# A change to a kernel

A Trainium2 kernel in Tile for eight cores. Each change is traced through the code before it is run; then its result is given, and at the end why.

## The inputs

From the reference program:

~~~python
D_MODEL = 1024
BATCH = 1
SEQ = 128
DEPTH = 2
DEC_BATCH = 1
DEC_SEQ = 512
PAST_LEN = 128
GRID_W = 64
MIX_WIDTH = D_MODEL
A_WIDTH = MIX_WIDTH // 2
A_HEADS = 4
A_DV = A_WIDTH // A_HEADS
A_DK = A_DV
QK = A_HEADS * A_DK
CONV_K = 3
DELTA_CHUNK = 64
B_WIDTH = MIX_WIDTH // 4
B_GROUPS = 4
B_GC = B_WIDTH // B_GROUPS
SGU_CHUNK = 128
C_WIDTH = MIX_WIDTH - A_WIDTH - B_WIDTH
POOL_WINDOWS = (2, 4, 8, 16)
C_GC = C_WIDTH // len(POOL_WINDOWS)
IN_SPLITS = (QK, QK, A_WIDTH, A_WIDTH, 2 * A_HEADS, 2 * A_HEADS, B_WIDTH, B_WIDTH, C_WIDTH)
IN_COLS = sum(IN_SPLITS)
FF_HIDDEN = ((8 * D_MODEL // 3 + 255) // 256) * 256
N_MOD = 6
EPS = 1e-6
kernel_name = 'hybrid_delta_sgu_pool_dit_step'
_first_inputs = setup_float32
_narrow_inputs = setup_float32
~~~

The reference program's inputs, by name, type and shape, before any split over the cores:

~~~text
x_prompt: bfloat16 [1, 128, 1024]
x_sample: bfloat16 [1, 512, 1024]
state_delta: bfloat16 [1, 2, 2, 4, 128, 128]
c: bfloat16 [1, 1024]
c_ctx: bfloat16 [1024]
w_in: bfloat16 [2, 1024, 2832]
conv_w: bfloat16 [2, 3, 1536]
a_log: bfloat16 [2, 2, 4]
dt_bias: bfloat16 [2, 2, 4]
delta_norm_g: bfloat16 [2, 128]
sgu_norm_g: bfloat16 [2, 256]
w_spatial: bfloat16 [2, 4, 128, 128]
b_spatial: bfloat16 [2, 4, 128]
w_pool: bfloat16 [2, 4, 64, 64]
pool_scale: bfloat16 [2, 256]
w_out: bfloat16 [2, 1024, 1024]
norm1_g: bfloat16 [2, 1024]
norm2_g: bfloat16 [2, 1024]
w_mod: bfloat16 [2, 1024, 6144]
b_mod: bfloat16 [2, 6144]
w_gu: bfloat16 [2, 1024, 5632]
w_down: bfloat16 [2, 2816, 1024]
norm_f: bfloat16 [1024]
~~~

## The kernel

This version passes the check below. Parts that the changes do not touch are left out, as marked.

~~~python
import numpy as np
import ml_dtypes
from concourse import mybir, bass
BF = mybir.dt.bfloat16
F32 = mybir.dt.float32
AF = mybir.ActivationFunctionType
ALU = mybir.AluOpType
AX = mybir.AxisListType
GRP = [list(range(8))]
# ... lines 10 to 15 stand in the diff
    hd = ("core_a", "core_b")
    return {
        "x_prompt": (None, a8, None),
        "x_sample": (None, a8, None),
        "state_delta": (None, None, "hbm", hd, None, None),
        "w_down": (None, a8, None),
        "w_spatial": (None, hd, None, None),
        "b_spatial": (None, hd, None),
        "w_pool": (None, hd, None, "hbm"),
        "norm1_g": (None, a8),
        "norm2_g": (None, a8),
        "pool_scale": (None, a8),
        "sgu_norm_g": (None, a8),
        "a_log": (None, "hbm", hd),
        "dt_bias": (None, "hbm", hd),
    }
def _consts():
    i = np.arange(128)
    tri0 = (i[:, None] <= i[None]).astype(np.float64)
    cols = [tri0, (1 - tri0) * NEG]
    cols.append(-1.0 * ((i[:, None] // 2 == i[None] // 2) & (i[:, None] % 2 == 0) & (i[None] % 2 == 1)))
    for l in range(1, 7):
        b = 1 << l
        sel = [c for c in range(128) if (c // b) % 2 == 0]
        cols.append(-1.0 * ((i[:, None] // (2 * b) == i[None, sel] // (2 * b)) & ((i[:, None] // b) % 2 == 1)))
    cdir = np.concatenate(cols, axis=1).astype(ml_dtypes.bfloat16)
    ident = np.eye(128).astype(ml_dtypes.bfloat16)
    pool = np.zeros((4, 128, 256))
    for g, win in enumerate((2, 4, 8, 16)):
        for which, seg in enumerate((64, 128)):
            for t in range(128):
                s0 = (t // seg) * seg
                p = t - s0
                lo = min(max(p - win // 2, 0), seg)
                hi = min(max(p + win - win // 2, 0), seg)
                pool[g, s0 + lo:s0 + hi, which * 128 + t] += 1.0 / (hi - lo)
# ... lines 52 to 59 left out
def kernel(tc, ins, outs):
    nc = tc.nc
    V, A, G, T, SP = nc.vector, nc.scalar, nc.gpsimd, nc.tensor, nc.sync
# ... lines 63 to 75 left out
    with ExitStack() as es:
        P = es.enter_context(tc.sbuf_pool(name="persist", bufs=1))
        W2 = es.enter_context(tc.sbuf_pool(name="work", bufs=2))
        W1 = es.enter_context(tc.sbuf_pool(name="work1", bufs=1))
# ... lines 80 to 82 left out
        def big(nm):
            return PB.tile([128, 1024], F32, name=nm, tag="big")
        def sm(nm):
            return PS.tile([128, 512], F32, name=nm, tag="sm")
        def pt(shape, dt, nm, tag=None):
            return P.tile(shape, dt, name=nm, tag=tag or nm)
# ... lines 89 to 96 left out
        I = Iw[:]
# ... lines 98 to 103 left out
        poolm = pt([128, 256], BF, "poolm")
        per = pt([128, 4], F32, "per")
        pec = pt([128, 256], F32, "pec")
        dm = pt([128, 2], F32, "dm")
# ... lines 108 to 117 left out
        def act(*a, **kw):
            return chained(lambda: A.activation(*a, **kw))
# ... lines 120 to 127 left out
        def expset():
            chained(lambda: A.preload_act_table_set("natural_log_exp_and_others"))
        def siluset():
            chained(lambda: A.preload_act_table_set("silu_and_others"))
        SP.dma_start(out=stA[0:8, :], in_=ins["c"][0].rearrange("(a b) -> a b", b=128))
        SP.dma_start(out=stA[8:16, :], in_=ins["c_ctx"][:].rearrange("(a b) -> a b", b=128))
        A.dma_start(out=Iw[:], in_=id_d[:, :])
        A.dma_start(out=xl[0:64, :], in_=ins["x_sample"][0])
        A.dma_start(out=xl[64:80, :], in_=ins["x_prompt"][0])
        A.dma_start(out=pec[:], in_=col_d[:, :])
# ... lines 138 to 146 left out
        G.dma_start(out=stA[28:30, :], in_=ins["norm1_g"][:, :])
        G.dma_start(out=stA[30:32, :], in_=ins["norm2_g"][:, :])
# ... lines 149 to 155 left out
        SP.dma_start(out=dm[:], in_=dir_d[ds(hf, 1), :, :].rearrange("a p n -> (a p) n"))
        JJ = pt([128, 2, 128], BF, "JJ")
        G.dma_start(out=cd[:], in_=cdir_d[:, :])
        G.dma_start(out=adt[:, 0:2], in_=ins["a_log"][:, :, :].flatten().partition_broadcast(128))
        G.dma_start(out=adt[:, 2:4], in_=ins["dt_bias"][:, :, :].flatten().partition_broadcast(128))
        G.dma_start(out=stB[0:8, :], in_=ins["norm_f"][:].rearrange("(a b) -> a b", b=128))
        G.dma_start(out=stB[26:28, :], in_=ins["delta_norm_g"][:, :])
        G.dma_start(out=stB[28:30, 32:64], in_=ins["pool_scale"][:, :])
        G.dma_start(out=stB[28:30, 96:128], in_=ins["pool_scale"][:, :])
        G.dma_start(out=stB[30:32, :], in_=ins["b_spatial"][:, 0, :])
# ... lines 166 to 168 left out
        V.memset(epc[:], EPS)
        epo = pt([128, 1], F32, "epo")
        V.memset(epo[:], EPS * EPS * 128)
# ... lines 172 to 187 left out
        SP.dma_start(out=poolm[:], in_=pool_d[ds(hh, 1), :, :].rearrange("a p n -> (a p) n"))
        def xchg(o, i, **kw):
            xchgs([(o, i)], **kw)
        def xchgs(pairs, **kw):
            with tc.collective(replica_groups=GRP, shared_outs=[o for o, _ in pairs], sems=1) as cc:
# ... lines 193 to 196 left out
                cc.wait_inc(recv, inc, acquire=[o for o, _ in pairs])
        def xchgs_each(items):
            with tc.collective(replica_groups=GRP, shared_outs=[o for o, _, _ in items], sems=len(items)) as cc:
                incs = [cc.remote_dma_broadcast_einops(o, i, remote_sem=cc.sems[n], **kw) for n, (o, i, kw) in enumerate(items)]
                for n, (o, _, _) in enumerate(items):
                    cc.wait_inc(cc.sems[n], incs[n], acquire=[o])
        def pair(nm):
            return big(nm)
        def blk(ps, f):
            o = (f // 4) * 512 + (f % 4) * 80
            return ps[:, o:o + 80]
# ... lines 208 to 227 left out
        pm = sm("pm0")
# ... lines 229 to 267 left out
        def send(nm, hh_):
            XA = [(pt([128, 4, 512], BF, f"XS{i}{nm}", f"XS{i}"), pt([128, 4, 128], BF, f"XP{i}{nm}", f"XP{i}")) for i in range(2)]
            aps = [[t[:] for t in x] for x in XA]
            with tc.collective(replica_groups=GRP, shared_outs=aps[0] + aps[1], sems=2) as cc:
                incs = []
                for i in range(2):
                    incs.append(sum(cc.remote_dma_broadcast_einops(r8k(XA[i][j]), hh_[i][j][:], remote_sem=cc.sems[i], repeat="R p k f -> S p k R f") for j in range(2)))
# ... lines 275 to 278 left out
        def warm(dep):
            pwm = sm("pwm")
# ... lines 281 to 284 left out
        zer = pt([128, 512], BF, "zer")
# ... lines 286 to 303 left out
        def r8(ap):
            return ap.rearrange("p (r n) -> p r n", r=8)
        def proj(ps, w, c0, c1, XA_, ks=range(8)):
# ... lines 307 to 313 left out
        ep = pt([128, 8, 3, 80], BF, "ep")
        ysd = pt([128, 5, 128], BF, "ysd")
        V.memset(ysd[:], 0.0)
        stp = pt([128, 2, 128], BF, "stp")
# ... lines 318 to 332 left out
        pv = pt([128, 32], F32, "pv")
        V.tensor_copy(pv[:], pst2[:, 0:32])
        ea = pt([128, 2], F32, "ea")
# ... lines 336 to 375 left out
        G.dma_start(out=sng[:], in_=ins["sgu_norm_g"][:, :].flatten().partition_broadcast(128))
        G.dma_start(out=wsp[:], in_=ins["w_spatial"][:, 0].rearrange("l t s -> t l s"))
        G.dma_start(out=wpl[:], in_=ins["w_pool"][:, 0].rearrange("l c d -> c l d"))
        G.dma_start(out=s0[:], in_=ins["state_delta"][0, :, 0, 0].rearrange("l k e -> k l e"))
        def load_wo(l):
# ... lines 381 to 385 left out
            for d_ in range(2):
                for i_, r0 in enumerate((512, 768)):
                    o_ = d_ * 64 + i_ * 32
                    SP.dma_start(out=b_[o_:o_ + 32], in_=wov[r0:r0 + 256, :].rearrange("(h d p) n -> d p h n", d=2, p=32)[d_])
            SP.dma_start(out=a_[:], in_=wov[0:512, :].rearrange("(r p) n -> p r n", p=128))
            return a_, b_
        def load_ff(l):
            gv = ins["w_gu"][l].rearrange("(k p) n -> p k n", p=128)
            g_ = pt([128, 8, 704], BF, f"wg{l}", "wg")
            d_ = pt([128, 3, 1024], BF, f"wd{l}", "wd")
            after(g_[:, 0, 0:1])
            after(g_[:, 0, 352:353])
            after(d_[:, 0, 0:1])
            after(d_[0:96, 2, 0:1])
            SP.dma_start(out=g_[:, :, 0:352], in_=gv[:, :, ds(pid * 352, 352)])
            SP.dma_start(out=g_[:, :, 352:704], in_=gv[:, :, ds(2816 + pid * 352, 352)])
            SP.dma_start(out=d_[:, 0:2, :], in_=ins["w_down"][l][0:256, :].rearrange("(k p) n -> p k n", p=128))
            SP.dma_start(out=d_[0:96, 2, :], in_=ins["w_down"][l][256:352, :])
            return g_, d_
        def late_consts():
            diags(1)
            sgh = pt([128, 64], F32, "sgh")
            V.tensor_scalar(sgh[:], sng[:], 0.5, None, ALU.mult)
            bsh = pt([128, 2], F32, "bsh")
            V.tensor_scalar(bsh[:], pv[:, 30:32], 0.5, None, ALU.mult)
            pws = sm("pws")
            for l in range(2):
                T.matmul(pws[:, l * 128:(l + 1) * 128], lhsT=wsp[:, l, :], rhs=I, start=True, stop=True)
            wsT = pt([128, 2, 128], BF, "wsT")
            V.tensor_copy(wsT[:], pws[:, 0:256].rearrange("p (l n) -> p l n", l=2))
            wp2 = pt([64, 2, 128], BF, "wp2")
            V.memset(wp2[:], 0.0)
            for d_ in range(2):
                V.tensor_scalar(wp2[:, :, d_ * 64 + 32:d_ * 64 + 64], wpl[:], dm[0:64, d_:d_ + 1], None, ALU.mult)
            return sgh, bsh, wsT, wp2
# ... lines 421 to 426 left out
        GR = ((0, 3), (3, 5))
        a2a = dict(rearrange="R p S f -> S p R f")
        gather = dict(repeat="R p f -> S p R f")
        def mods(l, pm, o):
            modmm(pm, o * 2, slabs[l * 4 + o])
        def mods_out(l, pm):
            n, b0 = (4, 0) if l == 0 else (6, 4)
            m = pt([128, n, 2], F32, f"ml{l}")
            V.tensor_tensor(m[:], pm[:, 0:2 * n].rearrange("p (a s) -> p a s", s=2), mb_[:, b0:b0 + n].unsqueeze(2).to_broadcast([128, n, 2]), ALU.add)
            V.tensor_tensor(m[:], m[:], mg_[:, b0:b0 + n].unsqueeze(2).to_broadcast([128, n, 2]), ALU.mult)
            ML_ = pt([128, 8, 2 * n], F32, f"ML{l}")
            return ML_[:], m[:].rearrange("p a b -> p (a b)"), gather
# ... lines 439 to 441 left out
        def mixer_body(l, w, gw, XA_):
            def u5(ap):
                return ap.rearrange("p (u n) -> p u n", n=128)
            qts = {}
            def sel_a(c, ps, parts=(0, 1)):
                if c not in qts:
                    qts[c] = W2.tile([128, 640], BF, name="qt", tag="qt")
                for i in parts:
                    o, n = ((0, 512), (512, 128))[i]
                    A.activation(qts[c][:, o:o + n], ps[:, o:o + n], AF.Identity, scale=dm[:, 0:1])
            def sel_v(c, ps, parts=(0, 1)):
                for i in parts:
                    if i == 0:
                        V.scalar_tensor_tensor(qf[c][:, 1:513], ps[:, 511::-1], dm[:, 1:2], qts[c][:, 0:512], ALU.mult, ALU.add)
                    else:
                        V.scalar_tensor_tensor(qf[c][:, 515:643], ps[:, 639:511:-1], dm[:, 1:2], qts[c][:, 512:640], ALU.mult, ALU.add)
            def conv_feat(c, pc, tps=range(3)):
                for tp_ in tps:
                    D = dg[:, l * 9 + c * 3 + tp_, :]
                    T.matmul(pc[:, 0:512], lhsT=D, rhs=qf[c][:, tp_:tp_ + 512], start=(tp_ == 0), stop=(tp_ == 2))
                    T.matmul(pc[:, 512:640], lhsT=D, rhs=qf[c][:, 514 + tp_:514 + tp_ + 128], start=(tp_ == 0), stop=(tp_ == 2))
# ... lines 463 to 467 left out
            def pj(ps, c, k0, k1):
                proj(ps, w, c * 128, c * 128 + 128, XA_, range(k0, k1))
# ... lines 470 to 473 left out
            def tok(t, k0, k1):
                if k0 == 0:
                    ptm_[t] = sm("ptm")
                for k in range(k0, k1):
                    T.matmul(ptm_[t][:, 0:160], lhsT=lhx(t, k), rhs=w[:, k, 528:688], start=(k == 0), stop=(k == 7))
            def tok_out(t, eng):
                if eng is A:
                    A.copy(tm[:, t, :], ptm_[t][:, 0:160])
                else:
                    V.tensor_copy(tm[:, t, :], ptm_[t][:, 0:160])
            psk = big("psk")
            pj(psk, 1, 0, 8)
            sel_a(1, psk, (0,))
            sel_v(1, psk, (0,))
            sel_a(1, psk, (1,))
            pgt = sm("pgt")
# ... lines 490 to 493 left out
            V.tensor_tensor(gt[:], pgt[:, 0:10].rearrange("p (t g) -> p g t", g=2), dtb[:, l, :].unsqueeze(2).to_broadcast([128, 2, 5]), ALU.add)
            ab = W2.tile([128, 2, 5], F32, name="ab", tag="ab")
            V.scalar_tensor_tensor(ab[:], gt[:], -1.0, gt[:], ALU.mult, ALU.max)
            sel_v(1, psk, (1,))
            act(ab[:], ab[:], AF.Exp, scale=-1.0)
            act(ab[:], ab[:], AF.Ln, bias=1.0)
            siluset()
            psq = big("psq")
            pj(psq, 0, 0, 5)
            V.scalar_tensor_tensor(ab[:], gt[:], 0.0, ab[:], ALU.max, ALU.add)
            V.tensor_tensor(ab[:], ab[:], cfc[:, l, :].unsqueeze(2).to_broadcast([128, 2, 5]), ALU.mult)
# ... lines 505 to 507 left out
            pc = big("pcf")
            conv_feat(1, pc)
            kc = pt([128, 640], BF, "kc")
            act(kc[:], pc[:, 0:640], AF.Silu)
            expset()
            pj(psq, 0, 5, 8)
            hlv = hl_[:].rearrange("p h c t -> p (h c) t")
            pgf = sm("pgf")
# ... lines 516 to 525 left out
            V.tensor_tensor(lb[:, 0], lb[:, 0], lb[:, 1], ALU.add)
            pgc = sm("pgc")
# ... lines 528 to 533 left out
            ex = W2.tile([128, 3, 5], F32, name="ex", tag="ex")
            V.tensor_tensor(ex[:, 1, :], gcs[:, 1], gcs[:, 0], ALU.subtract)
            pE = big("pE")
            for u0, nu in ((0, 4), (4, 1)):
                T.matmul(u5(pE[:, u0 * 128:(u0 + nu) * 128]), lhsT=I, rhs=mneg.unsqueeze(1).to_broadcast([128, nu, 128]), start=True, stop=False)
                for u in range(u0, u0 + nu):
                    for hl in range(2):
                        T.matmul(pE[:, u * 128:(u + 1) * 128], lhsT=ghl[:, hl, u:u + 1].to_broadcast([128, 128]), rhs=tri, start=False,
                                 stop=(hl == 1 and u == u0 + nu - 1))
            sqk = W1.tile([128, 640], BF, name="sqk", tag="sqk")
            V.tensor_tensor(sqk[:], kc[:], kc[:], ALU.mult)
            qraw = W1.tile([128, 640], BF, name="qraw", tag="qraw")
            V.tensor_copy(qraw[:], psq[:, 0:640])
            pn = sm("pn")
            for t in range(5):
                T.matmul(pn[:, t:t + 1], lhsT=sqk[:, t * 128:(t + 1) * 128], rhs=ones[:, 0:1], start=True, stop=True)
            pG = sm("pG")
            for u in range(4):
                for hl in range(2):
                    T.matmul(pG[:, u * 128:(u + 1) * 128], lhsT=ghl[:, hl, u:u + 1].to_broadcast([128, 128]), rhs=tri, start=(hl == 0), stop=(hl == 1))
            pkk = big("pkk")
            for t in range(5):
                ks = kc[:, t * 128:(t + 1) * 128]
                T.matmul(pkk[:, t * 128:(t + 1) * 128], lhsT=ks, rhs=ks, start=True, stop=True)
            lnn = W2.tile([128, 5], F32, name="lnn", tag="lnn")
            lcj = W2.tile([128, 2, 5], F32, name="lcj", tag="lcj")
            act(lnn[:], pn[:, 0:5], AF.Ln, bias=epc[:, 0:1])
            eg = pt([128, 512], BF, "eg")
            act(eg[:], pG[:], AF.Exp)
            tok(0, 0, 8)
            V.tensor_tensor(lcj[:, 0], lb[:, 0, :], lnn[:], ALU.subtract)
            V.tensor_tensor(lcj[:, 1], lcj[:, 0], gcs[:, 0], ALU.subtract)
            V.tensor_tensor(ex[:, 1, :], ex[:, 1, :], lcj[:, 0], ALU.add)
            tok_out(0, V)
            tok(1, 0, 8)
            dec = pt([128, 5, 128], BF, "dec")
            for t in range(5):
                act(dec[:, t, :], pE[:, t * 128:(t + 1) * 128], AF.Exp, bias=lcj[:, 1, t:t + 1])
            act(ex[:, 0, :], gcs[:, 0], AF.Exp)
            act(ex[:, 1, :], ex[:, 1, :], AF.Exp)
            act(ex[:, 2, :], gcs[:, 1], AF.Exp)
            rn0 = W2.tile([128, 5], F32, name="rn0", tag="rn0")
            act(rn0[:], lnn[:], AF.Exp, scale=0.5)
            siluset()
            X = pt([128, 5, 128], BF, "X")
            U = pt([128, 5, 128], BF, "U")
            TT = pt([128, 5, 128], BF, "TT")
# ... lines 581 to 604 stand in the diff
            G.tensor_tensor(kd[:], ktm[:], ex[:, 1, :].unsqueeze(2).to_broadcast([128, 5, 128]), ALU.mult)
            for o, n, f0, f1 in ((1, 512, 511, None), (515, 128, 639, 511)):
                q0 = W1.tile([128, n], BF, name=f"q0{n}", tag=f"q0{n}")
                G.tensor_scalar(q0[:], qraw[:, o - 1 if n == 512 else 512:640 if n == 128 else 512], dm[:, 0:1], None, ALU.mult)
                q1 = W1.tile([128, n], BF, name=f"q1{n}", tag=f"q1{n}")
                G.tensor_scalar(q1[:], qraw[:, f0:f1:-1], dm[:, 1:2], None, ALU.mult)
                G.tensor_tensor(qf[0][:, o:o + n], q0[:], q1[:], ALU.add)
            res = {}
            g1 = W1.tile([128, 5, 96], F32, name="g1", tag="g1")
            th = W1.tile([128, 5, 96], F32, name="th", tag="th")
            gl = pt([128, 5, 96], F32, "gl")
            gx = tm[:, :, 0:96]
            vn = W1.tile([128, 5, 32], BF, name="vn", tag="vn")
            vtm0 = pt([128, 5, 128], BF, "vtm0")
            vtm = pt([128, 5, 128], BF, "vtm")
            Am = pt([128, 3, 128], BF, "Am")
            def v_conv(t):
                if t == 0:
                    res["pcv"] = big("pcv")
                conv_tok(2, res["pcv"], t)
            def v_silu():
                act(vtm0[:], u5(res["pcv"][:, 0:640]), AF.Silu)
                G.tensor_tensor(vtm[:], vtm0[:], rn0[:].unsqueeze(2).to_broadcast([128, 5, 128]), ALU.mult)
            def gelu_sq():
                A.activation(g1[:], gx, AF.Square, scale=0.044715 ** 0.5)
            def gelu_arg():
                V.scalar_tensor_tensor(g1[:], g1[:], 1.0, gx, ALU.add, ALU.mult)
            def gelu_tanh():
# ... lines 633 to 638 stand in the diff
            def sgu_norm():
                rv = W2.tile([128, 5], F32, name="rv", tag="rv")
                V.tensor_reduce(rv[:], res["s2"][:], axis=AX.X, op=ALU.add)
                V.tensor_scalar(rv[:], rv[:], 1.0 / 64, 4 * EPS, ALU.mult, ALU.add)
# ... lines 643 to 670 stand in the diff
            def hcs(tl, b, sel, u0, u1):
                return tl[:, u0:u1].rearrange("p u (g two b) -> p u g two b", two=2, b=b)[:, :, :, sel, :]
            def hc1(tl, u, b, sel):
                return tl[:, u, :].rearrange("p (g two b) -> p g two b", two=2, b=b)[:, :, sel, :]
            for lv in range(1, 7):
# ... lines 676 to 707 stand in the diff
            pw = sm("pw")
            for t in range(4):
# ... lines 710 to 755 stand in the diff
                if i < 3:
# ... lines 757 to 834 stand in the diff
            for t in range(5):
# ... lines 836 to 841 stand in the diff
            if l == 0:
                items.append(mitem)
            else:
# ... lines 845 to 850 stand in the diff
            if l == 1:
                for l_ in range(2):
                    for d_ in range(2):
                        SP.dma_start(out=outs[2][0, l_, d_].rearrange("h k e -> k h e"),
                                     in_=sta[:].rearrange("p (h d) f -> p h d f", d=2)[:, :, d_, l_ * 128:(l_ + 1) * 128])
            eav = EA[:].rearrange("p (h d) n -> p h d n", d=2)
            oav = OA[:].rearrange("p (h d) n -> p h d n", d=2)
            po = sm("po")
            os_ = W1.tile([128, 4, 80], BF, name="os", tag="os")
            V.tensor_tensor(os_[:], oav[:, :, 0, :], oav[:, :, 1, :], ALU.add)
            so = W1.tile([128, 4, 80], BF, name="so", tag="so")
            A.activation(so[:], os_[:], AF.Square)
            T.matmul(po[:, 0:320], lhsT=ones[:], rhs=so[:].rearrange("p h n -> p (h n)"), start=True, stop=False, skip_group_check=True)
            T.matmul(po[:, 0:320].rearrange("p (h n) -> p h n", h=4), lhsT=ones[:], rhs=eav[:, :, 0, 160:240], start=False, stop=True, skip_group_check=True)
            eb = W1.tile([128, 4, 80], BF, name="eb", tag="eb")
            V.tensor_tensor(eb[:], eav[:, :, 0, 80:160], eav[:, :, 1, 80:160], ALU.add)
            ro = W1.tile([128, 4, 80], F32, name="ro", tag="ro")
            act(ro[:], po[:, 0:320].rearrange("p (h n) -> p h n", h=4), AF.Ln, bias=epo[:, 0:1], scale=1.0 / 128)
            act(ro[:], ro[:], AF.Exp, scale=-0.5)
            og = W1.tile([128, 4, 80], F32, name="og", tag="og")
            V.tensor_tensor(og[:], os_[:], eav[:, :, 0, 0:80], ALU.mult)
            yh = W1.tile([128, 4, 80], BF, name="yh", tag="yh")
            V.tensor_tensor(yh[:], og[:], ro[:], ALU.mult)
            pmx = pair("pmx")
            for f in range(8):
                for h_ in range(4):
                    T.matmul(blk(pmx, f), lhsT=wo[1][:, h_, f * 128:(f + 1) * 128], rhs=eb[:, h_, :], start=(f % 4 == 0 and h_ == 0), stop=True, skip_group_check=True)
            for f in range(8):
                for h_ in range(4):
                    acc(blk(pmx, f), wo[0][:, h_, f * 128:(f + 1) * 128], yh[:, h_, :])
            add_x(gcol, [half(pmx, 0), half(pmx, 1)])
        def ffn(XA_, wgd_, gc):
            g_, d_ = wgd_
            acts = []
            for j, (c0, n) in enumerate(((0, 128), (128, 128), (256, 96))):
                pg = big("pg")
                pu = big("pu")
# ... lines 888 to 895 left out
                act(sg[0:n, :], pg[0:n, 0:640], AF.Silu)
                ac = pt([128, 640], BF, f"ac{j}")
                V.tensor_tensor(ac[0:n, :], pu[0:n, 0:640], sg[0:n, :], ALU.mult)
                acts.append((ac, n))
            expset()
            drs = []
            for h_ in range(2):
                dp = pt([128, 8, 320], BF, f"dp{h_}")
                for q_ in range(4):
                    f = h_ * 4 + q_
                    pdn = big("pdn")
                    for k, (ac, n) in enumerate(acts):
                        T.matmul(pdn[:, 0:512], lhsT=d_[0:n, k, f * 128:(f + 1) * 128], rhs=ac[0:n, 0:512], start=(k == 0), stop=(k == 2))
                        T.matmul(pdn[:, 512:640], lhsT=d_[0:n, k, f * 128:(f + 1) * 128], rhs=ac[0:n, 512:640], start=(k == 0), stop=(k == 2))
                    o0 = q_ * 80
                    if q_ % 2 == 0:
                        A.activation(dp[:, :, o0:o0 + 64], r8(pdn[:, 0:512]), AF.Identity, scale=gc[:, f, 0:1])
                        V.tensor_scalar(dp[:, :, o0 + 64:o0 + 80], r8(pdn[:, 512:640]), gc[:, f, 1:2], None, ALU.mult)
                    else:
                        V.tensor_scalar(dp[:, :, o0:o0 + 64], r8(pdn[:, 0:512]), gc[:, f, 0:1], None, ALU.mult)
                        A.activation(dp[:, :, o0 + 64:o0 + 80], r8(pdn[:, 512:640]), AF.Identity, scale=gc[:, f, 1:2])
                dr = pt([128, 8, 320], BF, f"dr{h_}", f"XS{h_}")
                xchg(dr[:], dp[:], rearrange="R p S f -> S p R f")
                drs.append(dr)
            psu = pair("psu")
            for h_ in range(2):
                for R_ in range(8):
                    T.matmul(psu[:, h_ * 512:h_ * 512 + 320], lhsT=I, rhs=drs[h_][:, R_, :], start=(R_ == 0), stop=(R_ == 7))
            for h_ in range(2):
                s_ = slice(h_ * 4, h_ * 4 + 4)
                V.tensor_tensor(xf[:, s_, :], xf[:, s_, :], half(psu, h_), ALU.add)
        MLs = [None, None]
        late = None
        for l in range(2):
            if l == 0:
                late = late_consts()
# ... lines 932 to 936 left out
            if l == 0:
                G.tensor_copy(gate[:], XA[1][1][:, 0, 0:1])
# ... lines 939 to 945 left out
            if l == 0:
                pm = sm("pm2")
                for o_ in range(6):
                    mods(1, pm, o_)
                mitem = mods_out(1, pm)
                xchgs_each([mitem])
                MLs[1] = mitem[0]
            ffn(XA, wgd, M[:, :, o + 4:o + 6])
            if l == 0:
# ... lines 955 to 957 left out
                G.tensor_copy(gate[:], XA[1][1][:, 0, 0:1])
                wgd = load_ff(1)
        xa = W1.tile([128, 8, 80], BF, name="xb", tag="xb")
        for h_ in range(2):
            k_ = slice(h_ * 4, h_ * 4 + 4)
            V.tensor_tensor(xa[:, k_], xf[:, k_], pv[:, h_ * 4:h_ * 4 + 4].unsqueeze(2).to_broadcast([128, 4, 80]), ALU.mult)
        sq = W1.tile([128, 8, 80], BF, name="sqx", tag="sqx")
        for h_ in range(2):
            A.activation(sq[:, h_ * 4:h_ * 4 + 4, :], xf[:, h_ * 4:h_ * 4 + 4, :], AF.Square)
        pss = sm("pssf")
# ... lines 968 to 970 left out
        act(rt[:], pss[0:80, 0:1], AF.Ln, bias=epc[0:80, 0:1], scale=1.0 / 1024)
        act(rt[:], rt[:], AF.Exp, scale=-0.5)
        yts, YAs = [], []
        pxt = big("pxt")
        for h_ in range(2):
            for q_ in range(4):
                T.matmul(pxt[0:80, h_ * 512 + q_ * 128:h_ * 512 + (q_ + 1) * 128], lhsT=xa[:, h_ * 4 + q_, :], rhs=I, start=True, stop=True)
            yt = W2.tile([80, 512], BF, name="yt", tag="yt")
            if h_ == 0:
                A.activation(yt[:], pxt[0:80, 0:512], AF.Identity, scale=rt[:, 0:1])
            else:
                V.tensor_scalar(yt[:], pxt[0:80, 512:1024], rt[:, 0:1], None, ALU.mult)
            yts.append(yt)
            YAs.append(pt([80, 8, 512], BF, f"YA{h_}", ("woA", "woB")[h_]))
        xchgs_each([(YAs[h_][:], yts[h_][:], dict(repeat="R p f -> S p R f")) for h_ in range(2)])
        for h_ in range(2):
            SP.dma_start(out=outs[1][0][:, h_ * 512:(h_ + 1) * 512].rearrange("(r p) f -> p r f", p=64), in_=YAs[h_][0:64])
            A.dma_start(out=outs[0][0][:, h_ * 512:(h_ + 1) * 512].rearrange("(r p) f -> p r f", p=16), in_=YAs[h_][64:80])
~~~

## The check

Each version is built for the chip and then run in the instruction-level simulator with its race detector on. The run must end, and the outputs must be finite and agree with the reference within bounds. A version can fail by a data race, a semaphore race, a deadlock, NaN or inf, wrong values, a read of memory that it has not written, or a refusal by the build. The simulator fills memory that was never written with NaN and refuses most reads of bytes that still belong to an earlier tile. Tile gives a tile its slot at its first write; tiles of one tag take their slots in the order in which the code first writes them, while other ready work may be reordered; a deadlock over slots is found when the kernel is built.

## Change 1, to the kernel above

~~~diff
--- before.py
+++ after.py
@@ -10,6 +10,7 @@
 EPS = 1e-6
 NEG = -30000.0
 NSLAB = 10
+NMID = 6
 NWARM = 8
 def input_shard_spec():
     a8 = ("core_a", "core_b", "hbm")
@@ -581,24 +582,29 @@
             tA = [big("tA"), big("tB")]
             for u0, u1 in GR:
                 V.tensor_tensor(U[:, u0:u1], u5(pkk[:, u0 * 128:u1 * 128]), dec[:, u0:u1], ALU.mult)
+            tok(2, 0, 8)
+            tok_out(1, V)
             for u0, u1 in GR:
                 V.tensor_tensor(X[:, u0:u1], U[:, u0:u1], nm1.unsqueeze(1).to_broadcast([128, u1 - u0, 128]), ALU.mult)
-            tok(2, 0, 8)
+            tok(3, 0, 8)
             for g, (u0, u1) in enumerate(GR):
                 for t in range(u0, u1):
                     o = tA[g][:, (t - u0) * 128:(t - u0 + 1) * 128]
                     T.matmul(o, lhsT=X[:, t, :], rhs=I, start=True, stop=False)
                     T.matmul(o, lhsT=I, rhs=I, start=False, stop=True)
+            tok_out(2, A)
             for g, (u0, u1) in enumerate(GR):
                 V.tensor_copy(TT[:, u0:u1], u5(tA[g][:, 0:(u1 - u0) * 128]))
+            tok(4, 0, 8)
+            for g, (u0, u1) in enumerate(GR):
                 V.tensor_tensor(X[:, u0:u1], X[:, u0:u1], I.unsqueeze(1).to_broadcast([128, u1 - u0, 128]), ALU.add)
+            tok_out(3, A)
+            tok_out(4, A)
             pkT = big("pkT")
             for t in range(5):
                 T.matmul(pkT[:, t * 128:(t + 1) * 128], lhsT=kc[:, t * 128:(t + 1) * 128], rhs=I, start=True, stop=True)
             ktm = pt([128, 5, 128], BF, "ktm")
             A.copy(ktm[:], u5(pkT[:, 0:640]))
-            tok_out(1, A)
-            tok_out(2, A)
             Kt = pt([128, 4, 128], BF, "Kt")
             kd = pt([128, 5, 128], BF, "kd")
             G.tensor_tensor(Kt[:], ktm[:, 0:4, :], ex[:, 0, 0:4].unsqueeze(2).to_broadcast([128, 4, 128]), ALU.mult)
@@ -633,6 +639,7 @@
                 act(th[:], g1[:], AF.Tanh, scale=0.7978845608028654)
             def gelu_out():
                 V.scalar_tensor_tensor(gl[:], th[:], 1.0, gx, ALU.add, ALU.mult)
+            def s_sq():
                 s2 = W1.tile([128, 5, 64], F32, name="s2", tag="s2")
                 A.activation(s2[:], gl[:, :, 0:64], AF.Square)
                 res["s2"] = s2
@@ -643,28 +650,24 @@
                 G.tensor_tensor(rv[:], rv[:], mhalf[:], ALU.pow)
                 G.tensor_tensor(vn[:], gl[:, :, 0:32], rv[:].unsqueeze(2).to_broadcast([128, 5, 32]), ALU.mult)
             def cross_mm():
-                pA = sm("pA")
+                res["psv"] = big("psv")
                 for t in range(3):
-                    T.matmul(pA[:, t * 128:(t + 1) * 128], lhsT=kc[:, (t + 1) * 128:(t + 2) * 128], rhs=kc[:, t * 128:(t + 1) * 128], start=True, stop=True)
-                res["pA"] = pA
+                    T.matmul(res["psv"][:, 640 + t * 128:640 + (t + 1) * 128], lhsT=kc[:, (t + 1) * 128:(t + 2) * 128], rhs=kc[:, t * 128:(t + 1) * 128], start=True, stop=True)
             def cross_out():
                 for t in range(3):
-                    A.activation(Am[:, t, :], res["pA"][:, t * 128:(t + 1) * 128], AF.Identity, scale=ex[:, 0, t + 1:t + 2])
+                    A.activation(Am[:, t, :], res["psv"][:, 640 + t * 128:640 + (t + 1) * 128], AF.Identity, scale=ex[:, 0, t + 1:t + 2])
             L = lambda f, *a: (lambda: f(*a))
             def v_mm(k0, k1):
-                if k0 == 0:
-                    res["psv"] = big("psv")
                 pj(res["psv"], 2, k0, k1)
             def pool_in():
                 ppb = W1.tile([128, 5, 64], BF, name="ppb", tag="ppb")
                 G.tensor_copy(ppb[:], tm[:, :, 96:160])
                 res["ppb"] = ppb
-            fa = {1: [L(v_mm, 0, 2)], 2: [L(v_mm, 3, 5)], 3: [L(v_mm, 6, 8)], 4: [L(tok, 3, 4, 8), L(tok_out, 3, A)],
-                  5: [L(v_conv, 2), L(v_conv, 3), L(v_conv, 4)], 6: [L(tok, 4, 4, 8), L(tok_out, 4, A)]}
-            fb = {1: [L(v_mm, 2, 3)], 2: [L(v_mm, 5, 6)], 3: [L(tok, 3, 0, 4)], 4: [L(v_conv, 0), L(v_conv, 1), cross_mm, cross_out],
-                  5: [L(tok, 4, 0, 4)], 6: []}
-            ea = {1: [], 2: [], 3: [L(lambda: sel_a(2, res["psv"]))], 4: [], 5: [v_silu], 6: []}
-            ev = {1: [], 2: [], 3: [L(lambda: sel_v(2, res["psv"]))], 4: [], 5: [], 6: []}
+            fa = {1: [cross_mm, L(v_mm, 0, 2)], 2: [L(v_mm, 3, 5)], 3: [L(v_mm, 6, 8)], 4: [], 5: [L(v_conv, 1), L(v_conv, 2)], 6: []}
+            fb = {1: [L(v_mm, 2, 3)], 2: [L(v_mm, 5, 6)], 3: [], 4: [L(v_conv, 0)], 5: [L(v_conv, 3), L(v_conv, 4)], 6: []}
+            ea = {1: [gelu_sq], 2: [gelu_tanh], 3: [L(lambda: sel_a(2, res["psv"])), s_sq], 4: [cross_out], 5: [v_silu], 6: []}
+            ev = {1: [gelu_arg], 2: [gelu_out], 3: [L(lambda: sel_v(2, res["psv"]))], 4: [sgu_norm], 5: [], 6: []}
+            pool_in()
             def run(d, lv):
                 for f in d[lv]:
                     f()
@@ -676,32 +679,37 @@
                 b = 1 << lv
                 ng = 64 // b
                 h_ = Hn[lv - 1]
-                def pvg(g, o):
+                def pvw(ps, g, o):
                     u0, u1 = GR[g]
-                    return tA[g][:, o:o + (u1 - u0) * 64].rearrange("p (u g b) -> p u g b", u=u1 - u0, b=b)
-                def pv1(g, o, u):
+                    return ps[:, o:o + (u1 - u0) * 64].rearrange("p (u g b) -> p u g b", u=u1 - u0, b=b)
+                def pv1(ps, g, o, u):
                     o += (u - GR[g][0]) * 64
-                    return tA[g][:, o:o + 64].rearrange("p (g b) -> p g b", b=b)
+                    return ps[:, o:o + 64].rearrange("p (g b) -> p g b", b=b)
+                pT2 = []
                 for g, (u0, u1) in enumerate(GR):
                     for u in range(u0, u1):
-                        T.matmul(pv1(g, 0, u), lhsT=U[:, u, :], rhs=hc1(TT, u, b, 0), start=True, stop=True)
-                    V.tensor_tensor(hcs(h_, b, 0, u0, u1), pvg(g, 0),
+                        T.matmul(pv1(tA[g], g, 0, u), lhsT=U[:, u, :], rhs=hc1(TT, u, b, 0), start=True, stop=True)
+                    V.tensor_tensor(hcs(h_, b, 0, u0, u1), pvw(tA[g], g, 0),
                                     nml(lv).rearrange("p (g b) -> p g b", b=b).unsqueeze(1).to_broadcast([128, u1 - u0, ng, b]), ALU.mult)
                     if lv < 6:
-                        T.matmul(pvg(g, 512), lhsT=I, rhs=hcs(TT, b, 0, u0, u1), start=True, stop=True)
+                        pT2.append(sm("pT2"))
+                        T.matmul(pvw(pT2[g], g, 0), lhsT=I, rhs=hcs(TT, b, 0, u0, u1), start=True, stop=True)
                 run(fa, lv)
                 if lv < 6:
                     for g, (u0, u1) in enumerate(GR):
                         for u in range(u0, u1):
-                            T.matmul(pv1(g, 512, u), lhsT=X[:, u, :], rhs=hc1(h_, u, b, 0), start=False, stop=True, skip_group_check=True)
-                        A.copy(hcs(TT, b, 0, u0, u1), pvg(g, 512))
+                            T.matmul(pv1(pT2[g], g, 0, u), lhsT=X[:, u, :], rhs=hc1(h_, u, b, 0), start=False, stop=True, skip_group_check=True)
+                        A.copy(hcs(TT, b, 0, u0, u1), pvw(pT2[g], g, 0))
                 for g, (u0, u1) in enumerate(GR):
                     for u in range(u0, u1):
-                        T.matmul(pv1(g, 0 if lv == 6 else 192, u), lhsT=h_[:, u, :], rhs=hc1(X, u, b, 1), start=True, stop=True)
-                    V.tensor_tensor(hcs(X, b, 1, u0, u1), hcs(X, b, 1, u0, u1), pvg(g, 0 if lv == 6 else 192), ALU.add)
+                        T.matmul(pv1(tA[g], g, 192, u), lhsT=h_[:, u, :], rhs=hc1(X, u, b, 1), start=True, stop=True)
+                    V.tensor_tensor(hcs(X, b, 1, u0, u1), hcs(X, b, 1, u0, u1), pvw(tA[g], g, 192), ALU.add)
                 run(ea, lv)
                 run(ev, lv)
                 run(fb, lv)
+            def acc(o, lhsT, rhs):
+                return T.matmul(o, lhsT=lhsT, rhs=rhs, start=False, stop=True, skip_group_check=True)
+            sgh, bsh, wsT, wp2 = late
             pK = sm("pK")
             for t in range(3):
                 T.matmul(pK[:, t * 128:(t + 1) * 128], lhsT=Am[:, t, :], rhs=X[:, t + 1, :], start=True, stop=True)
@@ -710,46 +718,36 @@
                 T.matmul(pw[:, t * 128:(t + 1) * 128], lhsT=Kt[:, t, :], rhs=X[:, t, :], start=True, stop=True)
             nx1 = W2.tile([128, 5], F32, name="nx1", tag="nx1")
             G.tensor_scalar(nx1[:], ex[:, 1, :], -1.0, None, ALU.mult)
-            Gm = pt([128, 3, 128], BF, "Gm")
-            for t in range(3):
-                A.activation(Gm[:, t, :], pK[:, t * 128:(t + 1) * 128], AF.Identity, scale=nx1[:, t:t + 1])
             wTa = pt([128, 4, 128], BF, "wTa")
             V.tensor_scalar(wTa[:, 0, :], pw[:, 0:128], -1.0, None, ALU.mult)
             for t in range(1, 4):
                 V.tensor_scalar(wTa[:, t, :], pw[:, t * 128:(t + 1) * 128], ex[:, 2, t - 1:t], -1.0, ALU.mult, ALU.mult)
-            pzo = big("pzo")
+            Gm = pt([128, 3, 128], BF, "Gm")
+            for t in range(3):
+                A.activation(Gm[:, t, :], pK[:, t * 128:(t + 1) * 128], AF.Identity, scale=nx1[:, t:t + 1])
+            pzt = big("pzt")
             def pz(i):
-                return pzo[:, i * 128:(i + 1) * 128]
-            def acc(o, lhsT, rhs):
-                return T.matmul(o, lhsT=lhsT, rhs=rhs, start=False, stop=True, skip_group_check=True)
+                return pzt[:, i * 128:(i + 1) * 128]
             S = s0[:, l, :]
             T.matmul(pz(0), lhsT=X[:, 0, :], rhs=vtm[:, 0, :], start=True, stop=True, skip_group_check=True)
-            acc(pz(0), wTa[:, 0, :], S)
             for i in range(1, 4):
                 acc(pz(i), X[:, i, :], vtm[:, i, :])
+            pcq = big("pcq")
+            conv_feat(0, pcq, (0, 1))
+            acc(pz(0), wTa[:, 0, :], S)
             acc(pz(1), wTa[:, 1, :], S)
-            pp = sm("pp")
-            T.matmul(pp[:, 0:128], lhsT=X[:, 4, :], rhs=vtm[:, 4, :], start=True, stop=True)
-            pcq = big("pcq")
-            conv_feat(0, pcq)
+            conv_feat(0, pcq, (2,))
             qc = pt([128, 640], BF, "qc")
             act(qc[:], pcq[:, 0:640], AF.Silu)
-            gelu_sq()
-            gelu_arg()
-            gelu_tanh()
-            gelu_out()
-            sgu_norm()
-            pool_in()
-            A.activation(ep[:, :, 2, 0:64], r8(qc[:, 0:512]), AF.Square, scale=(EPS * 128 * 128) ** 0.5)
-            A.activation(ep[:, :, 2, 64:80], r8(qc[:, 512:640]), AF.Square, scale=(EPS * 128 * 128) ** 0.5)
             psz = big("psz")
-            Ss = [S]
-            vts = []
             qkd = pt([128, 5, 128], BF, "qkd")
             qd = pt([128, 512], BF, "qd")
             vtp = W2.tile([128, 128], BF, name="vtp", tag="vtp")
-            pm = None
-            for i in range(4):
+            sg1 = W1.tile([128, 5, 32], F32, name="sg1", tag="sg1")
+            ys = W1.tile([128, 5, 32], BF, name="ys", tag="ys")
+            Ss = [S]
+            vts = []
+            def step(i):
                 vt = pt([128, 128], BF, f"vt{i}")
                 V.tensor_copy(vt[:], pz(i))
                 vts.append(vt)
@@ -757,78 +755,79 @@
                     acc(pz(i + 1), Gm[:, i, :], vt[:])
                     pS = sm("pS")
                     T.matmul(pS[:, 0:128], lhsT=kd[:, i, :], rhs=vt[:], start=True, stop=True)
-                    Sn = pt([128, 128], BF, f"S{i}")
-                    V.scalar_tensor_tensor(Sn[:], Ss[i], ex[:, 2, i:i + 1], pS[:, 0:128], ALU.mult, ALU.add)
-                    Ss.append(Sn[:])
-                    if i == 0:
-                        V.tensor_copy(vtp[:], pp[:, 0:128])
-                        pkq = big("pkq")
-                        for t in range(5):
-                            T.matmul(pkq[:, t * 128:(t + 1) * 128], lhsT=kc[:, t * 128:(t + 1) * 128], rhs=qc[:, t * 128:(t + 1) * 128], start=True, stop=True)
-                        pj(psz, 3, 0, 2)
-                    if i:
-                        pj(psz, 3, 2 * i, 2 * i + 2)
-                    if i == 1:
-                        V.tensor_tensor(qkd[:], u5(pkq[:, 0:640]), dec[:], ALU.mult)
-                        G.tensor_tensor(qd[:], qc[:, 0:512], eg[:], ALU.mult)
-                    if i < 2:
-                        acc(pz(i + 2), wTa[:, i + 2, :], Ss[i + 1])
-            pS = sm("pSp")
-            T.matmul(pS[:, 0:128], lhsT=kd[:, 4, :], rhs=vtp[:], start=True, stop=True)
-            T.matmul(pS[:, 128:256], lhsT=vtp[:], rhs=qkd[:, 4, :], start=True, stop=True)
-            poB = sm("poB")
-            op = pt([128, 8, 80], BF, "op")
-            opv = op[:, :, 0:64].rearrange("p (u r) n -> p u r n", r=2)
-            oreg = {1: pzo[:, 512:640], 2: pzo[:, 640:768], 0: poB[:, 0:128], 3: poB[:, 128:256]}
+                    return pS
+            def state(i, pS):
+                Sn = pt([128, 128], BF, f"S{i}")
+                V.scalar_tensor_tensor(Sn[:], Ss[i], ex[:, 2, i:i + 1], pS[:, 0:128], ALU.mult, ALU.add)
+                Ss.append(Sn[:])
+                if i < 2:
+                    acc(pz(i + 2), wTa[:, i + 2, :], Sn[:])
+            pS = step(0)
+            pp = sm("pp")
+            T.matmul(pp[:, 0:128], lhsT=X[:, 4, :], rhs=vtm[:, 4, :], start=True, stop=True)
+            T.matmul(pp[:, 256:416].rearrange("p (t c) -> p t c", t=5), lhsT=wsT[:, l, :], rhs=vn[:], start=True, stop=True)
+            pj(psz, 3, 0, 2)
+            state(0, pS)
+            pS = step(1)
+            V.tensor_copy(vtp[:], pp[:, 0:128])
+            V.tensor_tensor(sg1[:], pp[:, 256:416].rearrange("p (t c) -> p t c", t=5), sgh[:, l * 32:(l + 1) * 32].unsqueeze(1).to_broadcast([128, 5, 32]), ALU.mult)
+            pkq = big("pkq")
+            for t in range(5):
+                T.matmul(pkq[:, t * 128:(t + 1) * 128], lhsT=kc[:, t * 128:(t + 1) * 128], rhs=qc[:, t * 128:(t + 1) * 128], start=True, stop=True)
+            pj(psz, 3, 2, 4)
+            state(1, pS)
+            pS = step(2)
+            V.tensor_tensor(qkd[:], u5(pkq[:, 0:640]), dec[:], ALU.mult)
+            G.tensor_tensor(qd[:], qc[:, 0:512], eg[:], ALU.mult)
+            pj(psz, 3, 4, 8)
+            state(2, pS)
+            step(3)
+            zs = W1.tile([128, 640], BF, name="zs", tag="zs")
+            act(zs[:], psz[:, 0:640], AF.Silu)
+            expset()
+            V.scalar_tensor_tensor(ys[:], sg1[:], bsh[:, l:l + 1], gl[:, :, 64:96], ALU.add, ALU.mult)
+            for d_ in range(2):
+                G.tensor_scalar(ysd[:, :, d_ * 64:d_ * 64 + 32], ys[:], dm[:, d_:d_ + 1], None, ALU.mult)
+            G.tensor_scalar(ep[:, :, 0, 0:64], r8(zs[:, 0:512]), pv[:, 26 + l:27 + l], None, ALU.mult)
+            G.tensor_scalar(ep[:, :, 0, 64:80], r8(zs[:, 512:640]), pv[:, 26 + l:27 + l], None, ALU.mult)
+            ppl = big("ppl")
+            for t in range(5):
+                T.matmul(ppl[0:64, t * 128:(t + 1) * 128], lhsT=res["ppb"][:, t, :], rhs=poolm[:, (0 if t < 4 else 128):(128 if t < 4 else 256)], start=True, stop=True)
+            pd = W1.tile([64, 640], BF, name="pd", tag="pd")
+            V.tensor_copy(pd[:], ppl[0:64, 0:640])
+            poA = sm("poA")
+            oreg = {1: poA[:, 0:128], 2: poA[:, 128:256]}
             def o_mm(i):
                 T.matmul(oreg[i], lhsT=Ss[i], rhs=qd[:, i * 128:(i + 1) * 128], start=True, stop=False)
                 T.matmul(oreg[i], lhsT=vts[i][:], rhs=qkd[:, i, :], start=False, stop=True)
+            op = pt([128, 8, 80], BF, "op")
+            opv = op[:, :, 0:64].rearrange("p (u r) n -> p u r n", r=2)
             otp = W1.tile([128, 128], BF, name="otp", tag="otp")
             otA = W1.tile([128, 256], BF, name="otA", tag="otA")
             otB = W1.tile([128, 256], BF, name="otB", tag="otB")
-            def flip(ps, lo, nat, u_lo, u_hi):
-                rev = ps[:, lo + 255:lo - 1 if lo else None:-1]
+            def flip(ps, nat, u_lo, u_hi):
+                rev = ps[:, 255::-1]
                 for j, u in enumerate((u_lo, u_hi)):
                     V.scalar_tensor_tensor(opv[:, u], rev[:, j * 128:(j + 1) * 128].rearrange("p (r n) -> p r n", r=2), dm[:, 1:2],
                                            nat[:, j * 128:(j + 1) * 128].rearrange("p (r n) -> p r n", r=2), ALU.mult, ALU.add)
             o_mm(1)
             o_mm(2)
-            A.activation(otA[:], pzo[:, 512:768], AF.Identity, scale=dm[:, 0:1])
+            A.activation(otA[:], poA[:, 0:256], AF.Identity, scale=dm[:, 0:1])
+            poB = sm("poB")
+            oreg.update({0: poB[:, 0:128], 3: poB[:, 128:256]})
             o_mm(0)
             o_mm(3)
             A.activation(otB[:], poB[:, 0:256], AF.Identity, scale=dm[:, 0:1])
-            A.activation(otp[:], pS[:, 128:256], AF.Identity, scale=dm[:, 0:1])
-            flip(pzo, 512, otA, 1, 2)
-            V.scalar_tensor_tensor(op[:, :, 64:80], pS[:, 255:127:-1].rearrange("p (r n) -> p r n", n=16), dm[:, 1:2],
+            flip(poA, otA, 1, 2)
+            flip(poB, otB, 0, 3)
+            pSp = sm("pSp")
+            T.matmul(pSp[:, 0:128], lhsT=vtp[:], rhs=qkd[:, 4, :], start=True, stop=True)
+            T.matmul(pSp[:, 128:256], lhsT=kd[:, 4, :], rhs=vtp[:], start=True, stop=True)
+            A.activation(otp[:], pSp[:, 0:128], AF.Identity, scale=dm[:, 0:1])
+            V.scalar_tensor_tensor(op[:, :, 64:80], pSp[:, 127::-1].rearrange("p (r n) -> p r n", n=16), dm[:, 1:2],
                                    otp[:].rearrange("p (r n) -> p r n", n=16), ALU.mult, ALU.add)
-            flip(poB, 0, otB, 0, 3)
-            pj(psz, 3, 6, 8)
-            zs = W1.tile([128, 640], BF, name="zs", tag="zs")
-            act(zs[:], psz[:, 0:640], AF.Silu)
-            expset()
-            G.tensor_scalar(ep[:, :, 0, 0:64], r8(zs[:, 0:512]), pv[:, 26 + l:27 + l], None, ALU.mult)
-            G.tensor_scalar(ep[:, :, 0, 64:80], r8(zs[:, 512:640]), pv[:, 26 + l:27 + l], None, ALU.mult)
-            A.copy(stp[:, l, :], pS[:, 0:128])
-            sgh, bsh, wsT, wp2 = late
-            ppb = res["ppb"]
-            ppl = big("ppl")
-            for t in range(5):
-                T.matmul(ppl[0:64, t * 128:(t + 1) * 128], lhsT=ppb[:, t, :], rhs=poolm[:, (0 if t < 4 else 128):(128 if t < 4 else 256)], start=True, stop=True)
-            pd = W1.tile([64, 640], BF, name="pd", tag="pd")
-            A.copy(pd[:], ppl[0:64, 0:640])
-            psg = big("psg")
-            T.matmul(psg[:, 0:160].rearrange("p (t c) -> p t c", t=5), lhsT=wsT[:, l, :], rhs=vn[:], start=True, stop=True)
-            sg1 = W1.tile([128, 5, 32], F32, name="sg1", tag="sg1")
-            V.tensor_tensor(sg1[:], psg[:, 0:160].rearrange("p (t c) -> p t c", t=5), sgh[:, l * 32:(l + 1) * 32].unsqueeze(1).to_broadcast([128, 5, 32]), ALU.mult)
-            ys = W1.tile([128, 5, 32], BF, name="ys", tag="ys")
-            V.scalar_tensor_tensor(ys[:], sg1[:], bsh[:, l:l + 1], gl[:, :, 64:96], ALU.add, ALU.mult)
-            for d_ in range(2):
-                G.tensor_scalar(ysd[:, :, d_ * 64:d_ * 64 + 32], ys[:], dm[:, d_:d_ + 1], None, ALU.mult)
-            if l == 0:
-                pm = sm("pm1")
-                for o in range(4):
-                    mods(0, pm, o)
-                mitem = mods_out(0, pm)
+            A.activation(ep[:, :, 2, 0:64], r8(qc[:, 0:512]), AF.Square, scale=(EPS * 128 * 128) ** 0.5)
+            A.activation(ep[:, :, 2, 64:80], r8(qc[:, 512:640]), AF.Square, scale=(EPS * 128 * 128) ** 0.5)
             pY = big("pY")
             T.matmul(pY[:, 0:512], lhsT=wp2[:, l, :], rhs=pd[:, 0:512], start=True, stop=True, skip_group_check=True)
             T.matmul(pY[:, 512:640], lhsT=wp2[:, l, :], rhs=pd[:, 512:640], start=True, stop=True, skip_group_check=True)
@@ -836,6 +835,12 @@
                 acc(pY[:, t * 128:(t + 1) * 128], ysd[:, t, :], I)
             A.activation(ep[:, :, 1, 0:64], r8(pY[:, 0:512]), AF.Identity, scale=pv[:, 28 + l:29 + l])
             A.activation(ep[:, :, 1, 64:80], r8(pY[:, 512:640]), AF.Identity, scale=pv[:, 28 + l:29 + l])
+            A.copy(stp[:, l, :], pSp[:, 128:256])
+            if l == 0:
+                pm = sm("pm1")
+                for o in range(4):
+                    mods(0, pm, o)
+                mitem = mods_out(0, pm)
             EA = pt([128, 8, 240], BF, "EA")
             OA = pt([128, 8, 80], BF, "OA")
             items = [(OA[:], op[:], a2a), (EA[:], ep[:].rearrange("p s a n -> p s (a n)"), a2a)]
@@ -845,6 +850,9 @@
                 sta = pt([128, 8, 256], BF, "sta", "dp0")
                 items.append((sta[:], stp[:].rearrange("p l e -> p (l e)"), gather))
             xchgs_each(items)
+            pwm = sm("pwm")
+            for _ in range(NMID):
+                T.matmul(pwm[:], lhsT=I, rhs=zer[:], start=True, stop=True)
             if l == 0:
                 MLs[0] = mitem[0]
             gcol = full(MLs[0][:, :, 0:2] if l == 0 else MLs[1][:, :, 4:6], "gf", W2)
~~~

### Trace

1. Hunks in order.
- Adds `NMID = 6`.
- Setup: `tok(1..4)` and their `tok_out` move ahead of the levels (tag "sm", SBUF `tm`).
- `s_sq` is split out of `gelu_out`. `cross_mm` and `cross_out` move from an "sm" tile to columns 640:1024 of `psv` (tag "big").
- The tables `fa`, `fb`, `ea`, `ev` are rewritten. `pool_in` moves before the levels.
- Level loop: the TT update moves from `tA[g]` column 512 to two "sm" tiles `pT2`. Level 6 uses offset 192.
- Tail: `pzt` replaces `pzo`. `step` and `state` replace the loop. `pp` also holds the SGU product at 256:416. `poA`, `poB` and `pSp` are "sm". ppl, pY and pm1 are reordered.
- `pwm` warm-up matmuls follow the exchange.

2. Setup tok reorder. Could "sm" rotation block? The pool sizes stand in left-out lines. Supposing two "sm" slots: tok(2) takes the slot freed by `tok_out(0, V)`. `tok_out(1, V)` is issued before `tok(3, 0, 8)`, and `tok_out(2, A)` before `tok(4, 0, 8)`. Each reader of the tile two back is written before the tile that needs its slot, and those readers depend only on earlier matmuls. `pool_in` reads `tm[:, :, 96:160]` for t = 0..4 after `tok_out(4, A)`, so every row it reads has a writer in front of it.

3. cross_mm in `psv`. Three 128-wide outputs run from 640 to 1024 and end exactly at the tile's edge, all in its second bank (512:1024). `pj(psv, 2, ...)` then uses 512:640 of that bank. Does a start in one destroy the other? The Trainium skill's PSUM page says a first matmul clears bits over the bank, not data. The cross products are single start-and-stop matmuls issued before `v_mm(0, 2)`, so nothing of theirs accumulates later, and no cross matmul falls inside v's group of eight. `cross_out` at `ea[4]` reads intact data.

4. GELU chain. `gelu_sq` is at ea[1], `gelu_arg` ev[1], `gelu_tanh` ea[2], `gelu_out` ev[2], `s_sq` ea[3], `sgu_norm` ev[4]. `gl` is written at level 2 before `s_sq` reads it, and `res["s2"]` is set at level 3 before level 4. `vn` is thus ready for the later `rhs=vn[:]`.

5. `pT2`. Per level two "sm" tiles are first written by the identity matmul, accumulated into by X·h, and read by `A.copy(hcs(TT...))`. Widths are 192 and 128 columns. For a group the identity matmul covers all its columns with start, then the `start=False` matmuls add. Level 2's first pT2 waits only for level 1's copy. Offset 192 in `tA[g]` at level 6 ends at 384 at most, inside one bank.

6. The v path through the tables. The loop body's order is `run(fa, lv)`, then the TT and X updates, then `run(ea, lv)`, `run(ev, lv)`, `run(fb, lv)`, with `run` calling each entry immediately. By levels:
- Level 1: cross_mm creates `psv`; v_mm(0,2); then in fb v_mm(2,3).
- Level 2: v_mm(3,5), then v_mm(5,6).
- Level 3: v_mm(6,8) in fa, then sel_a and sel_v in ea and ev. All k = 0..7 are done, so this order holds.
- Level 4: ea has cross_out; fb has `L(v_conv, 0)`, which creates `pcv`.
- Level 5: fa has `L(v_conv, 1), L(v_conv, 2)`. Then ea has `v_silu`. Only then does fb run `L(v_conv, 3), L(v_conv, 4)`.

7. Does `v_silu` need tiles 3 and 4? It reads `u5(res["pcv"][:, 0:640])`, five blocks of 128. `v_conv(t)` is `conv_tok(2, res["pcv"], t)`. The body of `conv_tok` is left out, but its argument t and the five calls over t = 0..4 match one 128-column block per call. So at the time of the read, columns 0:384 have been written and 384:640 have not.

8. Could Tile's dependency tracking save it? Dependencies follow the code's order. The ACTIVATE precedes the matmuls of t = 3, 4, so those become write-after-read accesses that must come after the activation. The tracker cannot turn a later write into a source for the earlier read. In the old tables t = 2, 3, 4 were in `fa[5]`, ahead of `ea[5]`; that order is gone. No other printed line writes `pcv`.

9. What stands in those bytes? `pcv` is a fresh "big" tile. Its slot was held by an earlier "big" tile, and the new tile has written only part of it. Columns 384:640 therefore hold an earlier tile's bytes, or NaN if nothing ever wrote there. The simulator refuses such a read, so the stop comes at this activation in layer 0, before any value reaches an output.

10. Remaining places, supposing three "big" slots. pzt, pcq and psz follow tA, tB and pcv; pkq takes the slot freed when qc is made; ppl takes one after `qkd` or step(3). For "sm", pS of step 0 and `pp` are live together; pS of step 1 follows `state(0, pS)`; pS of step 2 follows a reader of `pp` or of pS. `poA`, `poB` and `pSp` are each read before the slot two later is needed. No cycle shows. In `pzt`, `pz(0)` starts the bank, and the `acc` calls for i = 1..3 then find clear bits and overwrite.

11. Operands: GpSimd reads only SBUF in the added lines (`zs`, `ys`, `qc`, `eg`). `pwm` reads `I` and `zer` only. `oreg.update` comes before `o_mm(0)`. No rule is broken there.

12. Weighing: the only fault found is the level-5 order, and it is certain on every schedule, because program order alone fixes it. No slot cycle was found that would stop the build first. The forecast is a refused read of `pcv` columns 384:640 by `v_silu`, ahead of any NaN or wrong value downstream.

Verdict before the run: it reads memory that it has not written, or goes out of bounds (chance of passing: 3 in 100).

### Result

The version read memory that it had not written, or went out of bounds.

~~~text
concourse.bass_interp.WorkerFailure: Worker process crashed during simulation: 1 (exit code 1), 2 (exit code 1), 3 (exit code 1), 4 (exit code 1), 5 (exit code 1), 6 (exit code 1), 7 (exit code 1), 8 (exit code 1)
Worker 1 raised RuntimeError: Attempt to read data for psum tensor pcv_853 (id: 35) accessed memory that's potentially conflicting with
- psv_725 (line 85, id: 28)
~~~

## Trying a fix

Steps 6 to 9 found it. The message's `pcv_853` (id 35) is the half-written `pcv` that `v_silu` reads; `psv_725` (line 85, id 28) is the "big" tile whose bytes remain there. `v_silu` must follow `v_conv(4)`; `ea[6]` keeps the change's convolution split.

~~~diff
--- before.py
+++ after.py
@@ -666,5 +666,5 @@
             fa = {1: [cross_mm, L(v_mm, 0, 2)], 2: [L(v_mm, 3, 5)], 3: [L(v_mm, 6, 8)], 4: [], 5: [L(v_conv, 1), L(v_conv, 2)], 6: []}
             fb = {1: [L(v_mm, 2, 3)], 2: [L(v_mm, 5, 6)], 3: [], 4: [L(v_conv, 0)], 5: [L(v_conv, 3), L(v_conv, 4)], 6: []}
-            ea = {1: [gelu_sq], 2: [gelu_tanh], 3: [L(lambda: sel_a(2, res["psv"])), s_sq], 4: [cross_out], 5: [v_silu], 6: []}
+            ea = {1: [gelu_sq], 2: [gelu_tanh], 3: [L(lambda: sel_a(2, res["psv"])), s_sq], 4: [cross_out], 5: [], 6: [v_silu]}
             ev = {1: [gelu_arg], 2: [gelu_out], 3: [L(lambda: sel_v(2, res["psv"]))], 4: [sgu_norm], 5: [], 6: []}
             pool_in()
~~~

All five `v_conv` calls now stand before `v_silu`, and `vtm` is still written before `pz(0)` uses it. The patch adds no tile; `pcv` merely stays live through level 6, where `tA` and `tB` fill the other two of a likely three slots and no new "big" tile is asked for. The remaining risk is a fault hidden in the rewritten tail, such as a slot cycle or wrong accumulation. None shows in the printed lines, so a pass is likely. Chance of passing: 85 in 100.

The patched version passed the check.

The pass confirms that `v_silu` must be recorded after the last two `v_conv` calls; the patched version was not run on a chip. The patch cures the fault and leaves the split over `fa[5]` and `fb[5]` intact. It gives up the activation's place within level 5: it is now recorded after level 6's updates. The "likely three slots" of the forecast are a guess at left-out pool sizes. The printed lines show no second place to mend.

## Why change 1 failed

The rule is the simulator's, stated in the check: most reads of bytes that still belong to an earlier tile are refused, this activation's read among them. Before the change, `fb[4]` and `fa[5]` together recorded all five `v_conv` calls ahead of `ea[5]`, and that protected the activation.

A chip would be harmed too: nothing there refuses the read, and SiLU of stale `psv` values would enter `vtm` for t = 3 and 4, giving wrong values (not run).

The trace in hindsight. The forecast was right, by the right cause. Steps 6 to 9 decided it.

Step 1 is false where it says that `tok(1..4)` and their `tok_out` move ahead of the levels: `tok(1, 0, 8)` stands in unchanged lines, and `tok(2, 0, 8)`, `tok_out(1, A)` and `tok_out(2, A)` were already ahead of the levels. Only the calls for t = 3 and 4 come out of the tables `fa` and `fb`. In step 5, "Per level two "sm" tiles" holds for levels 1 to 5 only: `if lv < 6` leaves level 6 without `pT2`.

Step 10 is right about `pzt`: 8 blocks of 128 fp32 make two banks, and pz(1) to pz(3) share bank 0 with the start of pz(0), so the `acc` calls of the loop over i = 1..3, the first matmuls on those blocks, overwrite; the later `acc(pz(1), wTa[:, 1, :], S)` adds.

Steps 2 and 10 rested on guessed slot counts, and step 7 on the unseen `conv_tok`. The patched version's pass settles the doubt over slot deadlock, though not the counts themselves.

To carry over. When work is redistributed over tables of callbacks run in a fixed order, list for each tile every writer call and every reader call, and check that each reader is run after the writers of all the bytes that it reads.
